# Hybrid S5, convolution and feed-forward layer over prompt and samples

A Trainium2 kernel in Tile, and a series of changes to it. Each change is traced through the code, then its result is given.

The kernel normalizes 1024 prompt rows and 8 sample rows into eight transposed high/low pairs `xn`, and runs each weight product as three TensorE matmuls per K tile and column chunk over such pairs, into PSUM tag "mm" except for the `w_ff_out` product of the last feed-forward block, which uses "ms". The S5 branch walks eight blocks in a software pipeline: `coef` builds coefficient tiles, `s1` projects, `s2` scans on VectorE and `s3` forms outputs; the branch's inputs pass through DRAM tile `ud`, and the outputs of `s3` through `gd` and `gds`. A gated unit `mg` and a 31-tap convolution with layer norm are then merged in `pw`, and `w_out`, a blocked feed-forward and a final norm follow. SBUF pools hold tagged slots (21 of "a"; 8 "gy", 8 "mg" and 6 "b" in `pb`), and PSUM holds two "mm" and two "ms" slots. Data dependencies and slot releases order the engines, and each tag admits its tiles in code order.

## The inputs

The reference program's inputs, by name, type and shape:

~~~text
x_prompt: float32 [1, 1024, 1024]
x_sample: float32 [8, 1, 1024]
state_ssm_re: float32 [1, 8, 32, 64]
state_ssm_im: float32 [1, 8, 32, 64]
state_conv: float32 [1, 8, 30, 512]
g_mix: float32 [1, 1024]
w_in: float32 [1, 1024, 3584]
ssm_a_re: float32 [1, 32, 64]
ssm_a_im: float32 [1, 32, 64]
ssm_log_dt: float32 [1, 32]
ssm_b_re: float32 [1, 32, 64, 16]
ssm_b_im: float32 [1, 32, 64, 16]
ssm_c_re: float32 [1, 32, 16, 64]
ssm_c_im: float32 [1, 32, 16, 64]
ssm_d: float32 [1, 512]
w_glu: float32 [1, 512, 2048]
conv_w: float32 [1, 31, 512]
conv_b: float32 [1, 512]
conv_ln_g: float32 [1, 512]
conv_ln_b: float32 [1, 512]
w_pw: float32 [1, 512, 1024]
w_out: float32 [1, 1024, 1024]
g_ffn: float32 [1, 1024]
w_ff_in: float32 [1, 1024, 5632]
w_ff_out: float32 [1, 2816, 1024]
g_final: float32 [1024]
~~~

## The kernel

This version passes the check below.

~~~python
from contextlib import ExitStack
import concourse.bass as bass
import concourse.tile as tile
from concourse import mybir
from concourse.masks import make_identity
from concourse._compat import with_exitstack
F32 = mybir.dt.float32
F32R = mybir.dt.float32r
I32 = mybir.dt.int32
AF = mybir.ActivationFunctionType
ALU = mybir.AluOpType
MUL, ADD, SUB, MAXI, MINI = ALU.mult, ALU.add, ALU.subtract, ALU.max, ALU.min
P = 128
D = 1024
G = 32
NS = 64
TOK = 1032
MAGIC = 12582912.0
SIN_C = (-0.1666666716337204, 0.00833333283662796, -0.00019841086759697646,
         2.7536436846276047e-06, -2.4079518823327817e-08)
EXP_C = (1.0, 0.5, 0.1666666716337204, 0.04166635125875473, 0.008333282545208931,
         0.0013941391371190548, 0.0001990792661672458)
TWO_PI = (6.28125, 0.0019354820251464844, -1.7484555314695172e-07)
LN2 = (0.693145751953125, 1.428606765330187e-06)
PI = 3.1415927410125732
GELU_A = 1.5957691216057308
GELU_B = 0.07135481627159509
class S5:
    def __init__(self, tc, pool, ps, ins, ident, zi, zd):
        self.tc, self.nc, self.sp, self.ps = tc, tc.nc, pool, ps
        self.ident, self.zi, self.zd = ident, zi, zd
        self.tp = self.bp = None
        self.E, self.M, self.Q, self.cosi, self.st = {}, {}, {}, {}, {}
        (self.sre, self.sim, self.a_re, self.a_im, self.log_dt, self.b_re, self.b_im,
         self.c_re, self.c_im, self.d) = ins
    def t(self, shape, name, tag=None, bufs=1, dt=F32):
        if name[0] == "~":
            return self.tp.tile(shape, dt, name=name[1:], tag=name[1:], bufs=bufs)
        return (self.sp if self.bp is None else self.bp).tile(shape, dt, name=name, tag=tag or name, bufs=bufs)
    def exp(self, out, x, n):
        V = self.nc.vector
        xc = self.t([P, n], "~ex_x", bufs=1)
        V.tensor_scalar(xc, x, -87.0, 88.0, MAXI, MINI)
        m = self.t([P, n], "~ex_m", bufs=1)
        V.tensor_scalar(m, xc, 1.4426950408889634, MAGIC, MUL, ADD)
        V.tensor_scalar(m, m, -MAGIC, None, ADD)
        V.scalar_tensor_tensor(xc, m, -LN2[0], xc, MUL, ADD)
        V.scalar_tensor_tensor(xc, m, -LN2[1], xc, MUL, ADD)
        V.tensor_scalar(m, m, MAGIC, 127.0, ADD, ADD)
        e = self.t([P, n], "~ex_e", bufs=1, dt=I32)
        V.tensor_scalar(e, m.bitcast(I32), 23, None, ALU.logical_shift_left)
        p = self.t([P, n], "~ex_p", bufs=1)
        V.tensor_scalar(p, xc, EXP_C[6], None, MUL)
        for k in range(5, -1, -1):
            V.scalar_tensor_tensor(p, p, EXP_C[k], xc, ADD, MUL)
        V.scalar_tensor_tensor(out, p, 1.0, e.bitcast(F32), ADD, MUL)
    def cmul(self, o_re, o_im, ar, ai, br, bi, shape):
        V = self.nc.vector
        n = 1
        for s in shape:
            n *= s
        t1 = self.t([P, n], "~cm1", bufs=1)
        t2 = self.t([P, n], "~cm2", bufs=1)
        if len(shape) == 2:
            t1 = t1.rearrange("p (a b) -> p a b", a=shape[0])
            t2 = t2.rearrange("p (a b) -> p a b", a=shape[0])
        V.tensor_tensor(t1, ar, br, MUL)
        V.tensor_tensor(t2, ai, bi, MUL)
        V.tensor_tensor(o_re, t1, t2, SUB)
        V.tensor_tensor(t1, ar, bi, MUL)
        V.tensor_tensor(t2, ai, br, MUL)
        V.tensor_tensor(o_im, t1, t2, ADD)
    def load_a(self, dma):
        self.an = self.t([G, 2, 2, NS], "~an")
        self.ldt = self.t([P, G], "~ldt")
        dma.dma_start(self.ldt, self.log_dt[0:1, :].to_broadcast([P, G]))
        for i, a in enumerate((self.a_re, self.a_im)):
            dma.dma_start(self.an[:, i], a[0][:, None, :].to_broadcast([G, 2, NS]))
    def load_b(self, dma):
        self.cn = []
        for i, c in enumerate((self.c_re, self.c_im)):
            t = self.t([P, 4, 2, NS], "~cn", bufs=2)
            src = c[0].rearrange("(q g) c p -> (g c) q p", q=4)
            for r in range(2):
                dma.dma_start(t[:, :, r], src)
            self.cn.append(t)
        self.B = []
        for i, b in enumerate((self.b_re, self.b_im)):
            t = self.t([P, G, 16], f"B{i}")
            dma.dma_start(t[0:64], b[0].rearrange("g p c -> p g c"))
            dma.dma_start(t[64:128], t[0:64])
            self.B.append(t)
        self.dn = self.t([16, 512], "dn")
        dma.dma_start(self.dn, self.d[0:1, :].to_broadcast([16, 512]))
        self.h0n = self.t([P, 2, 3, NS], "~h0n")
        for i, h in enumerate((self.sre, self.sim, self.sre)):
            dma.dma_start(self.h0n[:, :, i], h[0].rearrange("(q s) g p -> (s g) q p", q=2))
    def prep(self):
        nc, V, A, T = self.nc, self.nc.vector, self.nc.scalar, self.nc.tensor
        ident = self.ident
        ps = self.ps.tile([P, 512], F32, name="pa", tag="ms")
        for i in range(2):
            T.transpose(ps[:, i * G:(i + 1) * G], self.an[:, i].rearrange("g a p -> g (a p)"), ident[:G, :G])
        aa = self.t([P, 2, G], "~aa")
        V.tensor_copy(aa.rearrange("p a g -> p (a g)"), ps[:, :2 * G])
        are, aim = aa[:, 0], aa[:, 1]
        dt = self.t([P, G], "~dt")
        self.exp(dt, self.ldt, G)
        th = self.t([P, 240], "~th")
        V.tensor_tensor(th[:, 0:G], dt, aim, MUL)
        tp = th[:, 0:G].rearrange("p (b i) -> p b i", i=4)
        to = th[:, 128:144].rearrange("p (b i) -> p b i", i=2)
        V.tensor_scalar(to[0:64], tp[0:64, :, 0:2], 8.0, None, MUL)
        V.tensor_scalar(to[64:128], tp[64:128, :, 2:4], 8.0, None, MUL)
        for k in range(1, 7):
            if k < 4:
                V.tensor_scalar(th[:, k * G:(k + 1) * G], th[:, 0:G], float(2 ** k), None, MUL)
            V.tensor_scalar(th[:, 128 + 16 * k:144 + 16 * k], th[:, 128:144], float(2 ** k), None, MUL)
        n = 240
        m = self.t([P, n], "~sc_m")
        V.tensor_scalar(m, th, 0.15915494309189535, MAGIC, MUL, ADD)
        V.tensor_scalar(m, m, -MAGIC, None, ADD)
        for c in TWO_PI:
            V.scalar_tensor_tensor(th, m, -c, th, MUL, ADD)
        y = self.t([P, 2, n], "~sc_y")
        m2 = self.t([P, n], "~sc_m2")
        V.tensor_scalar(m, th, -1.0, PI, MUL, ADD)
        V.scalar_tensor_tensor(m2, th, -1.0, th, MUL, MAXI)
        V.tensor_tensor(y[:, 1], m, th, MINI)
        V.tensor_scalar(y[:, 0], m2, -1.0, PI / 2, MUL, ADD)
        V.tensor_scalar(m, th, -1.0, -PI, MUL, ADD)
        V.tensor_tensor(y[:, 1], m, y[:, 1], MAXI)
        yf = y.rearrange("p a n -> p (a n)")
        z = self.t([P, 2 * n], "~sc_z")
        V.tensor_tensor(z, yf, yf, MUL)
        cs = self.t([P, 2, n], "~cs")
        q = cs.rearrange("p a n -> p (a n)")
        V.tensor_scalar(q, z, SIN_C[4], None, MUL)
        for k in range(3, -1, -1):
            V.scalar_tensor_tensor(q, q, SIN_C[k], z, ADD, MUL)
        V.scalar_tensor_tensor(q, q, 1.0, yf, ADD, MUL)
        ee = self.t([P, 4, G], "~ee")
        V.tensor_tensor(ee[:, 0], dt, are, MUL)
        for k in range(1, 4):
            V.tensor_scalar(ee[:, k], ee[:, 0], float(2 ** k), None, MUL)
        mag = self.t([P, 4, G], "mag")
        self.exp(mag.rearrange("p k g -> p (k g)"), ee.rearrange("p k g -> p (k g)"), 4 * G)
        self.mag = mag
        pw = self.t([P, 2, 9, G], "pw")
        nc.gpsimd.memset(pw[:, 0, 0], 1.0)
        nc.gpsimd.memset(pw[:, 1, 0], 0.0)
        for k in range(4):
            for r in range(2):
                V.tensor_tensor(pw[:, r, 2 ** k], mag[:, k], cs[:, r, k * G:(k + 1) * G], MUL)
        self.cmul(pw[:, 0, 3], pw[:, 1, 3], pw[:, 0, 1], pw[:, 1, 1], pw[:, 0, 2], pw[:, 1, 2], [G])
        b4 = [pw[:, r, 4:5].to_broadcast([P, 3, G]) for r in range(2)]
        self.cmul(pw[:, 0, 5:8], pw[:, 1, 5:8], pw[:, 0, 1:4], pw[:, 1, 1:4], b4[0], b4[1], [3, G])
        self.pw = pw
        den = self.t([P, G], "~den")
        q2 = self.t([P, 2, G], "~q2")
        t1, t2, t3, t4 = (self.t([P, G], f"~qt{i}") for i in range(4))
        nr = self.t([P, G], "~nr")
        V.tensor_tensor(t1, are, are, MUL)
        V.tensor_tensor(t2, aim, aim, MUL)
        V.tensor_tensor(t1, t1, t2, ADD)
        V.reciprocal(den, t1)
        V.tensor_scalar(nr, pw[:, 0, 1], -1.0, None, ADD)
        V.tensor_tensor(t1, nr, are, MUL)
        V.tensor_tensor(t2, pw[:, 1, 1], aim, MUL)
        V.tensor_tensor(t3, pw[:, 1, 1], are, MUL)
        V.tensor_tensor(t4, nr, aim, MUL)
        V.tensor_tensor(t1, t1, t2, ADD)
        V.tensor_tensor(t3, t3, t4, SUB)
        V.tensor_tensor(q2[:, 0], t1, den, MUL)
        V.tensor_tensor(q2[:, 1], t3, den, MUL)
        pr = self.t([P, 2, 8, G], "~pr")
        for i in range(8):
            nc.gpsimd.tensor_copy(pr[:, :, i], pw[:, :, 7 - i])
        qq = self.t([P, 2, 8, G], "~qq")
        qb = [q2[:, r:r + 1].to_broadcast([P, 8, G]) for r in range(2)]
        self.cmul(qq[:, 0], qq[:, 1], pr[:, 0], pr[:, 1], qb[0], qb[1], [8, G])
        self.C1 = self.t([P, 8, G], "C1")
        self.C2 = self.t([P, 8, G], "C2")
        A.copy(self.C1[0:64], qq[0:64, 0])
        A.copy(self.C1[64:128], qq[64:128, 1])
        A.mul(self.C2[0:64], qq[0:64, 1], -1.0)
        A.copy(self.C2[64:128], qq[64:128, 0])
        self.D1 = self.t([P, 8, G], "D1")
        self.D2 = self.t([P, 8, G], "D2")
        A.copy(self.D1[0:64], pw[0:64, 0, 1:9])
        A.mul(self.D1[64:128], pw[64:128, 1, 1:9], -1.0)
        A.mul(self.D2[0:64], pw[0:64, 1, 1:9], -1.0)
        A.mul(self.D2[64:128], pw[64:128, 0, 1:9], -1.0)
        self.ei = self.t([P, 1, G], "ei")
        A.mul(self.ei[0:64, 0], pw[0:64, 1, 1], -1.0)
        A.copy(self.ei[64:128, 0], pw[64:128, 1, 1])
        ec = self.t([P, 2, 16, 16], "ec")
        es = self.t([P, 2, 16, 16], "es")
        self.ec, self.es = ec, es
        nc.gpsimd.memset(ec[:, :, :, 0:1], 1.0)
        nc.gpsimd.memset(es[:, :, :, 0:1], 0.0)
        tt = [self.t([P, 2, 16, 8], f"~dt{i}") for i in range(4)]
        cf = cs[:, :, 128:240].rearrange("p a (k g) -> p a k g", g=16)
        for k in range(4):
            w = 2 ** k
            if k < 3:
                cb, sb_ = (cf[:, r, k:k + 5:4][:, :, :, None].to_broadcast([P, 2, 16, w]) for r in range(2))
                es_ = slice(0, 2)
            else:
                cb, sb_ = (cf[:, r, k:k + 1][:, :, :, None].to_broadcast([P, 1, 16, w]) for r in range(2))
                es_ = slice(0, 1)
            lo, hi = slice(0, w), slice(w, 2 * w)
            ta, tb, tc_, td = (t[:, es_, :, 0:w] for t in tt)
            V.tensor_tensor(ta, ec[:, es_, :, lo], cb, MUL)
            V.tensor_tensor(tb, es[:, es_, :, lo], sb_, MUL)
            V.tensor_tensor(tc_, ec[:, es_, :, lo], sb_, MUL)
            V.tensor_tensor(td, es[:, es_, :, lo], cb, MUL)
            V.tensor_tensor(ec[:, es_, :, hi], ta, tb, SUB)
            V.tensor_tensor(es[:, es_, :, hi], tc_, td, ADD)
        self.C = []
        for i in range(2):
            ps = self.ps.tile([P, 512], F32, name="pc", tag="ms")
            for q_ in range(4):
                T.transpose(ps[:, q_ * P:(q_ + 1) * P], self.cn[i][:, q_].rearrange("p a s -> p (a s)"), ident)
            t = self.t([P, G, 16], f"CT{i}")
            A.copy(t.rearrange("p g c -> p (g c)"), ps)
            self.C.append(t)
        self.Cc = self.t([P, G, 16], "Cc")
        A.copy(self.Cc[0:64], self.C[0][0:64])
        A.mul(self.Cc[64:128], self.C[1][64:128], -1.0)
        V.tensor_tensor(self.dn.rearrange("p (g c) -> p g c", g=G),
                        self.dn.rearrange("p (g c) -> p g c", g=G),
                        ident[0:16, None, 0:16].to_broadcast([16, G, 16]), MUL)
        ps = self.ps.tile([P, 512], F32, name="ph", tag="ms")
        for r in range(2):
            for q_ in range(2):
                T.transpose(ps[:, (2 * r + q_) * P:(2 * r + q_ + 1) * P],
                            self.h0n[:, q_, r:r + 2].rearrange("p a s -> p (a s)"), ident)
        self.h0 = self.t([P, 2, 8, G], "h0")
        A.copy(self.h0.rearrange("p r s g -> p (r s g)"), ps)
        self.xs = self.t([P, G, 8], "xs")
        self.hf = self.t([P, G], "hf")
    def coef(self, m):
        nc, V, A, T, SY = self.nc, self.nc.vector, self.nc.scalar, self.nc.tensor, self.nc.sync
        def build(out, s1, s2, k1, k2, gs):
            tmp = self.t([P, 4, 8, 16], "tmp", bufs=1)
            a = [s[:, gs, None, :].to_broadcast([P, 4, 8, 16]) for s in (s1, s2)]
            c = [k[:, :, gs].rearrange("p i g -> p g i")[:, :, :, None].to_broadcast([P, 4, 8, 16])
                 for k in (k1, k2)]
            V.tensor_tensor(out, a[0], c[0], MUL)
            V.tensor_tensor(tmp, a[1], c[1], MUL)
            V.tensor_tensor(out, out, tmp, ADD)
        pk = self.ps.tile([P, 512], F32, name="pk", tag="ms")
        for h in range(2):
            b = 2 * m + h
            gs = slice(4 * b, 4 * b + 4)
            W = self.t([P, 4, 8, 16], "W", bufs=1)
            build(W, self.B[0], self.B[1], self.C1, self.C2, gs)
            Wf = W.rearrange("p g i c -> p g (i c)")
            pe = self.ps.tile([P, 512], F32, name="pe", tag="ms")
            for g in range(4):
                T.transpose(pe[:, g * P:(g + 1) * P], Wf[:, g], self.ident)
                T.matmul(pk[:, 64 * h + g * 16:64 * h + (g + 1) * 16], Wf[:, g], self.Cc[:, 4 * b + g],
                         start=True, stop=False)
                T.matmul(pk[:, 64 * h + g * 16:64 * h + (g + 1) * 16], self.zd,
                         self.dn[:, (4 * b + g) * 16:(4 * b + g + 1) * 16], start=False, stop=True)
            E = self.t([P, 4, P], "E", bufs=2)
            A.copy(E.rearrange("p g s -> p (g s)"), pe)
            self.E[b] = E
        kv = self.t([P, 8, 16], "kv", bufs=1)
        A.copy(kv.rearrange("p g c -> p (g c)"), pk[:, :128])
        M = [self.t([P, 4, 8, 16], "M", bufs=4) for _ in range(2)]
        for h in range(2):
            self.M[2 * m + h] = M[h]
            nc.gpsimd.tensor_copy(M[h][:, :, 7], kv[:, 4 * h:4 * h + 4])
        for q in range(2):
            pm = self.ps.tile([P, 512], F32, name="pm", tag="ms")
            ks = range(4 * q, 4 * q + 4) if q == 0 else range(4, 7)
            for i, k in enumerate(ks):
                s = 7 - k
                T.matmul(pm[:, i * P:(i + 1) * P], self.zi[:, 16 * s:16 * s + P],
                         kv.rearrange("p g c -> p (g c)"), start=True, stop=True)
            n = len(ks)
            pv = pm[:, :n * P].rearrange("p (k g c) -> p g k c", k=n, g=8)
            for h in range(2):
                A.copy(M[h][:, :, 4 * q:4 * q + n], pv[:, 4 * h:4 * h + 4])
        pc = self.t([P, 3, 4, 8, 16], "pc", bufs=1)
        sl = slice(4 * m, 4 * m + 4)
        e1 = [e[:, 0, sl, None, :].to_broadcast([P, 4, 8, 16]) for e in (self.ec, self.es)]
        e2 = [e[:, 1, sl, 0:8][:, :, :, None].to_broadcast([P, 4, 8, 16]) for e in (self.ec, self.es)]
        V.tensor_tensor(pc[:, 0], e1[0], e2[0], MUL)
        V.tensor_tensor(pc[:, 2], e1[1], e2[1], MUL)
        V.tensor_tensor(pc[:, 1], e1[0], e2[1], MUL)
        V.tensor_tensor(pc[:, 0], pc[:, 0], pc[:, 2], SUB)
        V.tensor_tensor(pc[:, 2], e1[1], e2[0], MUL)
        V.tensor_tensor(pc[:, 1], pc[:, 1], pc[:, 2], ADD)
        A.mul(pc[:, 2], pc[:, 1], -1.0)
        pv = pc.rearrange("p s (b i) x y -> p s b (i x y)", i=2)
        for h in range(2):
            b = 2 * m + h
            gs = slice(4 * b, 4 * b + 4)
            t = self.t([P, 2, 4, P], "cosi", bufs=2)
            for hi_ in range(2):
                d = t[:, :, 2 * hi_:2 * hi_ + 2].rearrange("p s i n -> p s (i n)")
                SY.dma_start(d[0:64], pv[64 * hi_:64 * hi_ + 64, 0:2, h])
                SY.dma_start(d[64:128], pv[64 * hi_:64 * hi_ + 64, 0:3:2, h])
            self.cosi[b] = t
            Q = self.t([P, 4, 8, 16], "Q", bufs=2)
            build(Q, self.C[0], self.C[1], self.D1, self.D2, gs)
            self.Q[b] = Q
    def swap(self, dst, src):
        self.nc.sync.dma_start(dst[0:64], src[64:128])
        self.nc.sync.dma_start(dst[64:128], src[0:64])
    def s1(self, b, U):
        A, T = self.nc.scalar, self.nc.tensor
        E = self.E.pop(b)
        X = self.t([P, 4, P], "X", tag="XY", bufs=6)
        Y = self.t([P, 4, P], "Y", tag="XY", bufs=6)
        self.st[b] = (X, Y, U)
        for h in range(2):
            px = self.ps.tile([P, 512], F32, name="px", tag="ms")
            for g in range(2):
                T.matmul(px[:, g * 136:g * 136 + 136], E[:, 2 * h + g], U[:, 2 * h + g, 0:136],
                         start=True, stop=True)
            pv = px[:, :272].rearrange("p (g n) -> p g n", g=2)
            A.copy(X[:, 2 * h:2 * h + 2], pv[:, :, 8:136])
            A.copy(self.xs[:, 4 * b + 2 * h:4 * b + 2 * h + 2], pv[:, :, 0:8])
        self.swap(Y, X)
    def s2(self, b):
        V = self.nc.vector
        X, Y, _ = self.st[b]
        co, si = self.cosi[b][:, 0], self.cosi[b][:, 1]
        V.tensor_tensor(X, X, co, MUL)
        V.tensor_tensor(Y, Y, si, MUL)
        V.tensor_tensor(X, X, Y, ADD)
        for g in range(4):
            r8 = self.mag[:, 3, 4 * b + g:4 * b + g + 1].to_broadcast([P, P])
            V.tensor_tensor_scan(Y[:, g], r8, X[:, g], 0.0, MUL, ADD)
        self.swap(X, Y)
    def s3(self, b, gy_dma):
        nc, V, A, T = self.nc, self.nc.vector, self.nc.scalar, self.nc.tensor
        gs = slice(4 * b, 4 * b + 4)
        X, Y, U = self.st.pop(b)
        cosi = self.cosi.pop(b)
        co, si = cosi[:, 0], cosi[:, 1]
        M, Q = self.M.pop(b), self.Q.pop(b)
        V.tensor_tensor(Y, Y, co, MUL)
        V.tensor_tensor(X, X, si, MUL)
        H = self.t([P, 4, 136], "H", bufs=2)
        nc.gpsimd.memset(H[:, :, 0:1], 0.0)
        V.tensor_tensor(H[:, :, 1:128], Y[:, :, 0:127], X[:, :, 0:127], SUB)
        V.tensor_tensor(self.hf[:, gs], Y[:, :, 127], X[:, :, 127], SUB)
        nc.gpsimd.tensor_copy(H[:, :, 128:136], self.h0[:, 0, :, gs].rearrange("p s g -> p g s"))
        gy = self.t([P, 4, 136], "gy", bufs=2)
        Mf = M.rearrange("p g k c -> p g (k c)")
        Qf = Q.rearrange("p g k c -> p g (k c)")
        for h in range(2):
            py = self.ps.tile([P, 512], F32, name="py", tag="ms")
            for g in range(2):
                o = py[:, g * 136:g * 136 + 136]
                T.matmul(o, Qf[:, 2 * h + g], H[:, 2 * h + g], start=True, stop=False)
                T.matmul(o, Mf[:, 2 * h + g], U[:, 2 * h + g, 8:144], start=False, stop=True)
            o = py[:, :272]
            z = gy[:, 2 * h:2 * h + 2].rearrange("p g n -> p (g n)")
            A.activation(z, o, AF.Square)
            V.scalar_tensor_tensor(z, z, GELU_A / GELU_B, o, ADD, MUL)
            A.activation(z, z, AF.Sigmoid, scale=GELU_B)
            V.tensor_tensor(z, z, o, MUL)
        gy_dma(b, gy)
    def finish(self, rep, imp, res, ims):
        nc, V, A, T = self.nc, self.nc.vector, self.nc.scalar, self.nc.tensor
        ps = self.ps.tile([P, 512], F32, name="pf", tag="ms")
        T.transpose(ps[:G, :P], self.hf, self.ident)
        fo = self.t([G, P], "fo", tag="XY", bufs=6)
        A.copy(fo, ps[:G, :P])
        nc.sync.dma_start(rep[0, 0], fo[:, 0:64])
        nc.sync.dma_start(imp[0, 0], fo[:, 64:128])
        hn = self.t([P, 8, G], "hn", tag="XY", bufs=6)
        h2 = self.t([P, 8, G], "h2", tag="XY", bufs=6)
        V.tensor_tensor(hn, self.h0[:, 0], self.pw[:, 0, 1:2].to_broadcast([P, 8, G]), MUL)
        V.tensor_tensor(h2, self.h0[:, 1], self.ei[:, 0:1].to_broadcast([P, 8, G]), MUL)
        V.tensor_tensor(hn, hn, h2, ADD)
        V.tensor_tensor(hn, hn, self.xs.rearrange("p g s -> p s g"), ADD)
        ps = self.ps.tile([P, 512], F32, name="pf2", tag="ms")
        hv = hn.rearrange("p s g -> p (s g)")
        for q_ in range(2):
            T.transpose(ps[:, q_ * P:(q_ + 1) * P], hv[:, q_ * P:(q_ + 1) * P], self.ident)
        so = self.t([P, 2, P], "so", tag="XY", bufs=6)
        A.copy(so.rearrange("p q n -> p (q n)"), ps[:, :256])
        nc.sync.dma_start(res[0].rearrange("(q s) g p -> (s g) q p", q=2), so[:, :, 0:64])
        nc.sync.dma_start(ims[0].rearrange("(q s) g p -> (s g) q p", q=2), so[:, :, 64:128])
EPS = 1e-6
CH = 344
DFF = 2816
CW = 31
@with_exitstack
def hybrid_step(ctx: ExitStack, tc: tile.TileContext, x_prompt, x_sample, state_ssm_re, state_ssm_im,
                state_conv, g_mix, w_in, ssm_a_re, ssm_a_im, ssm_log_dt, ssm_b_re, ssm_b_im,
                ssm_c_re, ssm_c_im, ssm_d, w_glu, conv_w, conv_b, conv_ln_g, conv_ln_b, w_pw, w_out,
                g_ffn, w_ff_in, w_ff_out, g_final,
                y_p, y_s, re_p, im_p, conv_p, re_s, im_s, conv_s):
    nc = tc.nc
    V, A, T, GP, SY = nc.vector, nc.scalar, nc.tensor, nc.gpsimd, nc.sync
    w_in, w_glu, w_pw, w_out = w_in[0], w_glu[0], w_pw[0], w_out[0]
    w_ff_in, w_ff_out = w_ff_in[0], w_ff_out[0]
    xk = x_prompt[0].rearrange("(j k) d -> k j d", k=8)
    yk = y_p[0].rearrange("(j k) d -> k j d", k=8)
    xsm, ysm = x_sample[:, 0, :], y_s[:, 0, :]
    cp = ctx.enter_context(tc.tile_pool(name="cp", bufs=1))
    wp = ctx.enter_context(tc.tile_pool(name="wp", bufs=2))
    pa = ctx.enter_context(tc.tile_pool(name="pa", bufs=NA))
    mm = ctx.enter_context(tc.tile_pool(name="mm", bufs=2, space=bass.MemoryType.PSUM))
    ms = ctx.enter_context(tc.tile_pool(name="ms", bufs=2, space=bass.MemoryType.PSUM))
    dp = ctx.enter_context(tc.tile_pool(name="dp", bufs=1, space=bass.MemoryType.DRAM))
    ud = dp.tile([512, TOK], F32, name="ud")
    gd = dp.tile([P, G, P], F32, name="gd")
    gds = dp.tile([512, 8], F32, name="gds")
    uid = [0]
    def nm(s):
        uid[0] += 1
        return f"{s}_{uid[0]}"
    def sa(name, shape=(P, TOK), dt=F32):
        return pa.tile(list(shape), dt, name=nm(name), tag="a")
    def sb(name, shape=(P, TOK), dt=F32, tag="b"):
        return pb.tile(list(shape), dt, name=nm(name), tag=tag, bufs=NBT[tag])
    def hp():
        return tc.high_priority(offset=HPO)
    def c3(ap):
        return ap.rearrange("p (c n) -> p c n", c=3)
    def wload(src, r0, kt, c0, pool=None):
        with hp():
            raw = wp.tile([P, kt, P], F32, name=nm("wr"), tag="wr")
            SY.dma_start(raw, src[r0:r0 + kt * P, c0:c0 + P].rearrange("(t p) m -> p t m", p=P))
            hi = wp.tile([P, kt, P], F32R, name=nm("wh"), tag="wh")
            lo = wp.tile([P, kt, P], F32R, name=nm("wl"), tag="wl")
            A.copy(hi, raw)
            V.tensor_tensor(lo, raw, hi.bitcast(F32), SUB)
        return hi, lo
    def mpsum():
        return mm.tile([P, 3, 512], F32, name=nm("mm"), tag="mm")
    def mtile(w, acts, first=True, last=True, pt=None, chunks=(0, 1, 2)):
        hi, lo = w
        n = len(acts)
        for k in range(n):
            ah, al = acts[k]
            for i, (ww, aa) in enumerate(((hi, ah), (hi, al), (lo, ah))):
                for c in chunks:
                    T.matmul(pt[:, c, :CH], ww[:, k], aa[:, c * CH:(c + 1) * CH],
                             start=(k == 0 and i == 0), stop=(k == n - 1 and i == 2))
    def lin(src, c0, acts, r0=0):
        w = wload(src, r0, len(acts), c0)
        pt = mpsum()
        mtile(w, acts, pt=pt)
        return pt[:, :, :CH]
    def split(src, hi, lo, g=None):
        if g is None:
            A.copy(hi, src)
            V.tensor_tensor(lo, src, hi.bitcast(F32), SUB)
        else:
            A.mul(hi, src, g)
            V.scalar_tensor_tensor(lo, src, g, hi.bitcast(F32), MUL, SUB)
    def rsqrt(ss, n, scale, r=P):
        v = cp.tile([P, 9], F32, name=nm("rv"), tag="rv", bufs=2)[:r, :n]
        y = cp.tile([P, 9], I32, name=nm("ry"), tag="ry", bufs=3)[:r, :n]
        t = cp.tile([P, 9], F32, name=nm("rt"), tag="rt", bufs=2)[:r, :n]
        V.tensor_scalar(v, ss, scale, EPS, MUL, ADD)
        V.tensor_scalar(y, v.bitcast(I32), -0.5, 1597463007.0, MUL, ADD)
        f = y.bitcast(F32)
        for _ in range(3):
            V.tensor_tensor(t, f, f, MUL)
            V.tensor_tensor(t, t, v, MUL)
            V.tensor_scalar(t, t, -0.5, 1.5, MUL, ADD)
            V.tensor_tensor(f, f, t, MUL)
        return f
    ident = cp.tile([P, P], F32, name="ident")
    make_identity(nc, ident)
    ones = cp.tile([P, P], F32, name="ones")
    GP.memset(ones, 1.0)
    e5, e5t, est = ExitStack(), ExitStack(), ExitStack()
    sp = e5.enter_context(tc.tile_pool(name="s5p", bufs=1))
    tp = e5t.enter_context(tc.tile_pool(name="s5t", bufs=1))
    px = est.enter_context(tc.tile_pool(name="px", bufs=7))
    groups = ((0, 1, 2), (3, 4, 5), (6, 7, 8))
    xt = [None] * 9
    def load_x(k):
        xt[k] = px.tile([P, D], F32, name=nm("xt"), tag="xt")
        if k < 8:
            SY.dma_start(xt[k], xk[k])
        else:
            SY.dma_start(xt[k][0:8], xsm)
    for k in groups[0]:
        load_x(k)
    gv = cp.tile([28, P], F32, name="gv")
    for r0, src, n in ((0, g_mix, 8), (8, g_ffn, 8), (16, conv_b, 4), (20, conv_ln_g, 4), (24, conv_ln_b, 4)):
        A.dma_start(gv[r0:r0 + n], src[0].rearrange("(r p) -> r p", p=P))
    w01 = [wload(w_in, 0, 8, P * m) for m in range(2)]
    for gr in groups[1:]:
        for k in gr:
            load_x(k)
    pt = ms.tile([P, 512], F32, name="pgv", tag="ms")
    T.transpose(pt[:, :28], gv, ident[:28, :28])
    gt = cp.tile([P, 28], F32, name="gt")
    V.tensor_copy(gt, pt[:, :28])
    gmx, gff, cbt, lng, lnb = (gt[:, a:b] for a, b in ((0, 8), (8, 16), (16, 20), (20, 24), (24, 28)))
    xn = [(sa("xh", dt=F32R), sa("xl", dt=F32R)) for _ in range(8)]
    def norm_group(gr):
        n = len(gr)
        ss = cp.tile([P, 3], F32, name=nm("ss"), tag="ss", bufs=2)
        if 8 in gr:
            GP.memset(ss, 1.0)
        junk = sa("junk", (P, D))
        for i, k in enumerate(gr):
            r = P if k < 8 else 8
            A.activation(junk[:r], xt[k][:r], AF.Square, accum_out=ss[:r, i:i + 1])
        f = rsqrt(ss, n, 1.0 / D)
        for i, k in enumerate(gr):
            r = P if k < 8 else 8
            V.tensor_scalar(xt[k][:r], xt[k][:r], f[:r, i:i + 1], None, MUL)
        w = sum(P if k < 8 else 8 for k in gr)
        c0 = gr[0] * P
        for kt in range(8):
            pt = ms.tile([P, 512], F32, name=nm("ptr"), tag="ms")
            for i, k in enumerate(gr):
                r = P if k < 8 else 8
                T.transpose(pt[:, i * P:i * P + r], xt[k][:r, kt * P:(kt + 1) * P], ident[:r, :r])
            h, l = xn[kt]
            split(pt[:, :w], h[:, c0:c0 + w], l[:, c0:c0 + w], gmx[:, kt:kt + 1])
    def u_out(m, z):
        ut = sa("ut")
        with hp():
            A.copy(c3(ut), z)
        GP.dma_start(ud[m * P:(m + 1) * P], ut)
    up = [mpsum() for _ in range(2)]
    for c, gr in enumerate(groups):
        norm_group(gr)
        for m in range(2):
            mtile(w01[m], xn, pt=up[m], chunks=(c,))
    for m in range(2):
        u_out(m, up[m][:, :, :CH])
    for m in range(2, 4):
        u_out(m, lin(w_in, m * P, xn))
    zi = cp.tile([P, 240], F32, name="zi")
    GP.memset(zi, 0.0)
    GP.tensor_copy(zi[:, :P], ident)
    zd = cp.tile([16, P], F32, name="zd")
    GP.memset(zd, 0.0)
    GP.tensor_copy(zd[:, 112:128], ident[0:16, 0:16])
    est.close()
    s5 = S5(tc, sp, ms, (state_ssm_re, state_ssm_im, ssm_a_re, ssm_a_im, ssm_log_dt, ssm_b_re, ssm_b_im,
                         ssm_c_re, ssm_c_im, ssm_d), ident, zi, zd)
    s5.tp = tp
    s5.load_a(GP)
    s5.load_b(GP)
    s5.prep()
    e5t.close()
    bp = ctx.enter_context(ExitStack())
    s5.bp = bp.enter_context(tc.tile_pool(name="s5b", bufs=1, reuse_waits="tile"))
    def gy_dma(b, gy):
        SY.dma_start(gd[:, 4 * b:4 * b + 4], gy[:, :, 0:128])
        SY.dma_start(gds[64 * b:64 * b + 64].rearrange("(g c) s -> c g s", g=4), gy[0:16, :, 128:136])
    def load_u(m):
        U = s5.bp.tile([P, 8, 144], F32, name=nm("U"), tag="U", bufs=2)
        GP.memset(U[:, :, 0:8], 0.0)
        GP.memset(U[:, :, 136:144], 0.0)
        um = ud[m * P:(m + 1) * P]
        for k in range(8):
            SY.dma_start(U[16 * k:16 * k + 16, :, 8:136],
                         um[:, P * k:P * k + P].rearrange("(g c) j -> c g j", g=8))
        SY.dma_start(U[112:128, :, 0:8], um[:, D:].rearrange("(g c) s -> c g s", g=8))
        SY.dma_start(U[0:16, :, 136:144], um[:, D:].rearrange("(g c) s -> c g s", g=8))
        return U
    s5.coef(0)
    U = None
    for t in range(10):
        if t < 8:
            if t % 2 == 0:
                U = load_u(t // 2)
            s5.s1(t, U[:, 4 * (t % 2):4 * (t % 2) + 4])
        if 1 <= t < 9:
            s5.s2(t - 1)
        if t >= 2:
            s5.s3(t - 2, gy_dma)
        if t % 2 == 1 and t < 7:
            s5.coef(t // 2 + 1)
    s5.finish(re_p, im_p, re_s, im_s)
    bp.close()
    e5.close()
    cc = []
    for m in range(4):
        z = lin(w_in, 1024 + m * P, xn)
        sg = sa("sg")
        with hp():
            A.activation(c3(sg), z, AF.Sigmoid)
        z = lin(w_in, 512 + m * P, xn)
        c = sa("c")
        with hp():
            V.tensor_tensor(c3(c), z, c3(sg), MUL)
        cc.append(c)
    pb = ctx.enter_context(tc.tile_pool(name="pb", bufs=1, reuse_waits="tile"))
    gy = []
    for m in range(4):
        t = sb("gyt")
        for g in range(8):
            SY.dma_start(t[16 * g:16 * g + 16, :D].rearrange("c (k j) -> c k j", k=8),
                         gd[:, 8 * m + g].rearrange("(k c) j -> c k j", k=8))
        SY.dma_start(t[:, D:], gds[m * P:(m + 1) * P])
        h, l = sb("gyh", dt=F32R, tag="gy"), sb("gyl", dt=F32R, tag="gy")
        split(t, h, l)
        gy.append((h, l))
    mg = []
    for m in range(8):
        z = lin(w_in, 1536 + m * P, xn)
        t = sb("mg", tag="mg")
        with hp():
            A.activation(c3(t), z, AF.Sigmoid)
        z = lin(w_glu, D + m * P, gy)
        sg = sa("ysg")
        with hp():
            A.activation(c3(sg), z, AF.Sigmoid)
            V.tensor_tensor(t, t, sg, MUL)
        z = lin(w_glu, m * P, gy)
        with hp():
            V.tensor_tensor(c3(t), z, c3(t), MUL)
        mg.append(t)
    cwn = cp.tile([CW, 512], F32, name="cwn")
    A.dma_start(cwn, conv_w[0])
    pt = ms.tile([P, 512], F32, name="pcw", tag="ms")
    for m in range(4):
        T.transpose(pt[:, m * CW:(m + 1) * CW], cwn[:, m * P:(m + 1) * P], ident[:CW, :CW])
    cw = cp.tile([P, 4, CW], F32, name="cw")
    A.copy(cw.rearrange("p m i -> p (m i)"), pt[:, :4 * CW])
    scn = sb("scn", (120, 2, 512))
    A.dma_start(scn, state_conv[0].rearrange("(q s) i c -> (s i) q c", q=2))
    A.dma_start(conv_s[0][:, 0:CW - 2], state_conv[0][:, 1:CW - 1])
    ncv = ms.tile([P, 512], F32, name="ncv", tag="ms")
    for m in range(4):
        tq = sb("tq", (P, 40))
        A.copy(tq[:, :32].rearrange("p (j k) -> p k j", j=4),
               cc[m][:, :D].rearrange("p (k j) -> p k j", k=8)[:, :, 124:128])
        A.copy(tq[:, 32:40], cc[m][:, D:])
        T.transpose(ncv[:40, m * P:(m + 1) * P], tq, ident)
    nco = sb("nco", (40, 512))
    A.copy(nco, ncv[:40])
    SY.dma_start(conv_p[0, 0], nco[2:32])
    SY.dma_start(conv_s[0][:, CW - 2], nco[32:40])
    acc = []
    for m in range(4):
        c = cc[m]
        a = sb("acc")
        cv = c[:, :D].rearrange("p (k j) -> p k j", k=8)
        av = a[:, :D].rearrange("p (k j) -> p k j", k=8)
        V.tensor_scalar(a[:, :D], c[:, :D], cw[:, m, CW - 1:CW], cbt[:, m:m + 1], MUL, ADD)
        for s in range(1, CW):
            ja, b = divmod(s, 8)
            w = cw[:, m, CW - 1 - s:CW - s]
            o = av[:, b:8, ja:P]
            V.scalar_tensor_tensor(o, cv[:, 0:8 - b, 0:P - ja], w, o, MUL, ADD)
            if b:
                o = av[:, 0:b, ja + 1:P]
                V.scalar_tensor_tensor(o, cv[:, 8 - b:8, 0:P - ja - 1], w, o, MUL, ADD)
        pt = ms.tile([P, 512], F32, name=nm("psc"), tag="ms")
        for q in range(2):
            T.transpose(pt[:, q * 120:(q + 1) * 120], scn[:, q, m * P:(m + 1) * P], ident[:120, :120])
        pr = cp.tile([P, 8, CW - 1], F32, name=nm("pr"), tag="pr", bufs=1)
        rd = cp.tile([P, 8], F32, name=nm("rd"), tag="rd", bufs=2)
        V.tensor_tensor(pr, pt[:, :240].rearrange("p (s i) -> p s i", s=8),
                        cw[:, m:m + 1, 0:CW - 1].to_broadcast([P, 8, CW - 1]), MUL)
        V.tensor_reduce(rd, pr, mybir.AxisListType.X, ADD)
        V.scalar_tensor_tensor(rd, c[:, D:], cw[:, m, CW - 1:CW], rd, MUL, ADD)
        V.tensor_scalar(a[:, D:], rd, cbt[:, m:m + 1], None, ADD)
        acc.append(a)
    def stat_rstd(ssq, scale, rb):
        pt = ms.tile([P, 512], F32, name=nm("pst"), tag="ms")
        for k in range(9):
            r = P if k < 8 else 8
            T.matmul(pt[:r, k:k + 1], ssq[:, k * P:k * P + r], ones[:, 0:1], start=True, stop=True)
        st = cp.tile([P, 9], F32, name=nm("st"), tag="st", bufs=2)
        GP.memset(st[:, 8:9], 1.0)
        V.tensor_copy(st[:, 0:8], pt[:, 0:8])
        V.tensor_copy(st[0:8, 8:9], pt[0:8, 8:9])
        f = rsqrt(st, 9, scale)
        for q in range(3):
            pt = ms.tile([P, 512], F32, name=nm("prb"), tag="ms")
            ks = range(4 * q, min(4 * q + 4, 9))
            for k in ks:
                r = P if k < 8 else 8
                dg = cp.tile([P, P], F32, name=nm("dg"), tag="dg", bufs=2)
                V.tensor_scalar(dg[:r, :r], ident[:r, :r], f[:r, k:k + 1], None, MUL)
                T.matmul(pt[:, (k - 4 * q) * P:(k - 4 * q) * P + r], ones[:r, :], dg[:r, :r],
                         start=True, stop=True)
            w = 512 if q < 2 else 8
            A.copy(rb[:, 512 * q:512 * q + w], pt[:, :w])
        return rb
    s = sa("lns")
    V.tensor_tensor(s, acc[0], acc[1], ADD)
    V.tensor_tensor(s, s, acc[2], ADD)
    V.tensor_tensor(s, s, acc[3], ADD)
    mu = sa("mu")
    for c in range(3):
        pt = ms.tile([P, 512], F32, name=nm("pmu"), tag="ms")
        T.matmul(pt[:, :CH], ones, s[:, c * CH:(c + 1) * CH], start=True, stop=True)
        A.mul(mu[:, c * CH:(c + 1) * CH], pt[:, :CH], 1.0 / 512)
    sq = sa("lnq")
    for m in range(4):
        V.tensor_tensor(acc[m], acc[m], mu, SUB)
        if m == 0:
            A.activation(sq, acc[m], AF.Square)
        else:
            A.activation(s, acc[m], AF.Square)
            V.tensor_tensor(sq, sq, s, ADD)
    rb = stat_rstd(sq, 1.0 / 512, sa("rb"))
    ch = []
    for m in range(4):
        a = acc[m]
        V.scalar_tensor_tensor(a, a, lng[:, m:m + 1], rb, MUL, MUL)
        sg = sa("csg")
        A.activation(sg, a, AF.Sigmoid, bias=lnb[:, m:m + 1])
        V.scalar_tensor_tensor(a, a, lnb[:, m:m + 1], sg, ADD, MUL)
        h, l = sb("cah", dt=F32R, tag="gy"), sb("cal", dt=F32R, tag="gy")
        split(a, h, l)
        ch.append((h, l))
    gb = {}
    def gate_b(m):
        z = lin(w_in, 2560 + m * P, xn)
        gb[m] = sb("gb")
        with hp():
            A.activation(c3(gb[m]), z, AF.Sigmoid)
    mh = []
    def pw(m):
        z = lin(w_pw, m * P, ch)
        with hp():
            V.tensor_tensor(c3(gb[m]), z, c3(gb[m]), MUL)
        V.tensor_tensor(mg[m], mg[m], gb[m], ADD)
        h, l = sa("mh", dt=F32R), sa("ml", dt=F32R)
        split(mg[m], h, l)
        mh.append((h, l))
    for m in range(4):
        gate_b(m)
    for m in range(4):
        gate_b(m + 4)
        pw(m)
    for m in range(4, 8):
        pw(m)
    x1, xg = [], []
    sq = sb("ssq")
    for m in range(8):
        with hp():
            xc = wp.tile([P, 8, P], F32, name=nm("xc"), tag="wr")
            SY.dma_start(xc, x_prompt[0][:, m * P:(m + 1) * P].rearrange("(j k) d -> j k d", k=8))
        xcs = cp.tile([8, P], F32, name=nm("xcs"), tag="xcs", bufs=2)
        SY.dma_start(xcs, xsm[:, m * P:(m + 1) * P])
        xT = sb("xT")
        for q in range(3):
            pt = ms.tile([P, 512], F32, name=nm("pxt"), tag="ms")
            if q < 2:
                for i in range(4):
                    T.transpose(pt[:, i * P:(i + 1) * P], xc[:, 4 * q + i], ident)
                A.copy(xT[:, 512 * q:512 * q + 512], pt)
            else:
                T.transpose(pt[:, :8], xcs, ident[:8, :8])
                A.copy(xT[:, D:], pt[:, :8])
        z = lin(w_out, m * P, mh)
        x = sb("x1", tag="mg")
        with hp():
            V.tensor_tensor(c3(x), z, c3(xT), ADD)
        x1.append(x)
        if m == 0:
            A.activation(sq, x, AF.Square)
        else:
            A.activation(xT, x, AF.Square)
            V.tensor_tensor(sq, sq, xT, ADD)
        h, l = sb("xgh", dt=F32R, tag="gy"), sa("xgl", dt=F32R)
        split(x, h, l, gff[:, m:m + 1])
        xg.append((h, l))
    rb = stat_rstd(sq, 1.0 / D, sb("rb"))
    def ff_in(n):
        z = lin(w_ff_in, n * P, xg)
        g1, s1 = sb("g1"), sb("s1")
        with hp():
            V.tensor_tensor(c3(g1), z, c3(rb), MUL)
        A.activation(s1, g1, AF.Sigmoid)
        V.tensor_tensor(g1, g1, s1, MUL)
        z = lin(w_ff_in, DFF + n * P, xg)
        with hp():
            V.tensor_tensor(c3(s1), z, c3(rb), MUL)
        V.tensor_tensor(g1, g1, s1, MUL)
        h, l = sa("fh", dt=F32R), sa("fl", dt=F32R)
        split(g1, h, l)
        return h, l
    blocks = FBLK
    starts = [sum(blocks[:i]) for i in range(len(blocks))]
    hid = [ff_in(n) for n in range(blocks[0])]
    for b in range(len(blocks)):
        nxt = []
        last = b == len(blocks) - 1
        if not last:
            nxt.append(ff_in(starts[b + 1]))
            if b == len(blocks) - 2:
                nxt += [ff_in(starts[b + 1] + i) for i in range(1, blocks[b + 1])]
            for m in range(8):
                z = lin(w_ff_out, m * P, hid, r0=starts[b] * P)
                with hp():
                    V.tensor_tensor(c3(x1[m]), z, c3(x1[m]), ADD)
            nxt += [ff_in(starts[b + 1] + i) for i in range(len(nxt), blocks[b + 1])]
            hid = nxt
    gf = wp.tile([P, D], F32, name="gf", tag="wr")
    SY.dma_start(gf, g_final[None, :].to_broadcast([P, D]))
    nb = blocks[-1]
    wl = []
    for m in range(8):
        raw = wp.tile([P, nb, P], F32, name=nm("wr"), tag="wr")
        SY.dma_start(raw, w_ff_out[starts[-1] * P:, m * P:(m + 1) * P].rearrange("(t p) m -> p t m", p=P))
        if m % 2 == 0:
            hh, ll = sa("wlh", (P, 2, nb, P), F32R), sb("wll", (P, 2, nb, P), F32R)
        h, l = hh[:, m % 2], ll[:, m % 2]
        A.copy(h, raw)
        V.tensor_tensor(l, raw, h.bitcast(F32), SUB)
        wl.append((h, l))
    for gr in groups:
        c0 = gr[0] * P
        w = sum(P if k < 8 else 8 for k in gr)
        for m in range(8):
            pt = ms.tile([P, 512], F32, name=nm("pfo"), tag="ms")
            for k in range(nb):
                for i, (a, b) in enumerate(((0, 0), (0, 1), (1, 0))):
                    T.matmul(pt[:, :w], wl[m][a][:, k], hid[k][b][:, c0:c0 + w],
                             start=(k == 0 and i == 0), stop=(k == nb - 1 and i == 2))
            with hp():
                V.tensor_tensor(x1[m][:, c0:c0 + w], pt[:, :w], x1[m][:, c0:c0 + w], ADD)
        for k in gr:
            r = P if k < 8 else 8
            pt = mpsum()
            for m in range(8):
                T.transpose(pt[:r, m // 4, (m % 4) * P:(m % 4 + 1) * P], x1[m][:, k * P:k * P + r], ident)
            yo = sb("yo", (P, D))
            ss = cp.tile([P, 3], F32, name=nm("ss"), tag="ss", bufs=2)
            A.activation(yo[:r].rearrange("p (a b) -> p a b", a=2), pt[:r, 0:2], AF.Square,
                         accum_out=ss[:r, 0:1])
            f = rsqrt(ss[:r, 0:1], 1, 1.0 / D, r)
            V.scalar_tensor_tensor(yo[:r].rearrange("p (a b) -> p a b", a=2), pt[:r, 0:2], f[:r, 0:1],
                                   gf[:r].rearrange("p (a b) -> p a b", a=2), MUL, MUL)
            SY.dma_start(yk[k] if k < 8 else ysm, yo[:r])
NA = 21
NBT = {"gy": 8, "mg": 8, "b": 6}
HPO = 3000
FBLK = [5, 5, 5, 4, 3]
_INS = ['x_prompt', 'x_sample', 'state_ssm_re', 'state_ssm_im', 'state_conv', 'g_mix', 'w_in', 'ssm_a_re',
        'ssm_a_im', 'ssm_log_dt', 'ssm_b_re', 'ssm_b_im', 'ssm_c_re', 'ssm_c_im', 'ssm_d', 'w_glu', 'conv_w',
        'conv_b', 'conv_ln_g', 'conv_ln_b', 'w_pw', 'w_out', 'g_ffn', 'w_ff_in', 'w_ff_out', 'g_final']
_OUTS = [(1, 1024, 1024), (8, 1, 1024), (1, 1, 32, 64), (1, 1, 32, 64), (1, 1, 30, 512),
         (1, 8, 32, 64), (1, 8, 32, 64), (1, 8, 30, 512)]
def kernel(**inputs):
    import numpy as _np
    import concourse.bacc as _bacc
    from concourse.bass_utils import run_bass_kernel_spmd as _run
    nc = _bacc.Bacc("TRN2", target_bir_lowering=False, num_devices=1)
    arrays, args = {}, []
    for name in _INS:
        a = _np.ascontiguousarray(inputs[name])
        arrays[f"in_{name}_dram"] = a
        args.append(nc.dram_tensor(f"in_{name}_dram", a.shape, mybir.dt.from_np(a.dtype), kind="ExternalInput").ap())
    for i, shape in enumerate(_OUTS):
        args.append(nc.dram_tensor(f"out_{i}_dram", shape, F32, kind="ExternalOutput").ap())
    with tile.TileContext(nc, schedule_with_timeline_sim=True) as tc:
        hybrid_step(tc, *args)
    r = _run(nc, [arrays], core_ids=[0])
    return tuple(r.results[0][f"out_{i}_dram"] for i in range(len(_OUTS)))
~~~

## The check

Each version is built for the chip and then run in the instruction-level simulator with its race detector on. The run must end, and the outputs must be finite and agree with the reference within bounds. A version can fail by a data race (a PSUM bank conflict among them), a semaphore race, a deadlock, NaN or inf, wrong values, a read of memory that it has not written, or a refusal by the build. The simulator fills memory that was never written with NaN and refuses most reads of bytes that still belong to an earlier tile. Tile gives a tile its slot at its first write; tiles of one tag take their slots in the order in which the code first writes them, while other ready work may be reordered; a deadlock over slots is found when the kernel is built.

## Change 1, to the kernel above

~~~diff
--- before.py
+++ after.py
@@ -639,7 +639,7 @@
                cc[m][:, :D].rearrange("p (k j) -> p k j", k=8)[:, :, 124:128])
         A.copy(tq[:, 32:40], cc[m][:, D:])
         T.transpose(ncv[:40, m * P:(m + 1) * P], tq, ident)
-    nco = sb("nco", (40, 512))
+    nco = sb("nco", (40, 512), tag="mg")
     A.copy(nco, ncv[:40])
     SY.dma_start(conv_p[0, 0], nco[2:32])
     SY.dma_start(conv_s[0][:, CW - 2], nco[32:40])
@@ -719,6 +719,21 @@
         h, l = sb("cah", dt=F32R, tag="gy"), sb("cal", dt=F32R, tag="gy")
         split(a, h, l)
         ch.append((h, l))
+    mg = []
+    for m in range(8):
+        z = lin(w_in, 1536 + m * P, xn)
+        t = sb("mg", tag="mg")
+        with hp():
+            A.activation(c3(t), z, AF.Sigmoid)
+        z = lin(w_glu, D + m * P, gy)
+        sg = sa("ysg")
+        with hp():
+            A.activation(c3(sg), z, AF.Sigmoid)
+            V.tensor_tensor(t, t, sg, MUL)
+        z = lin(w_glu, m * P, gy)
+        with hp():
+            V.tensor_tensor(c3(t), z, c3(t), MUL)
+        mg.append(t)
     gb = {}
     def gate_b(m):
         z = lin(w_in, 2560 + m * P, xn)
@@ -861,7 +876,7 @@
         args.append(nc.dram_tensor(f"in_{name}_dram", a.shape, mybir.dt.from_np(a.dtype), kind="ExternalInput").ap())
     for i, shape in enumerate(_OUTS):
         args.append(nc.dram_tensor(f"out_{i}_dram", shape, F32, kind="ExternalOutput").ap())
-    with tile.TileContext(nc, schedule_with_timeline_sim=True) as tc:
+    with tile.TileContext(nc) as tc:
         hybrid_step(tc, *args)
     r = _run(nc, [arrays], core_ids=[0])
     return tuple(r.results[0][f"out_{i}_dram"] for i in range(len(_OUTS)))
~~~

The change moves `nco` to tag "mg", builds `mg` a second time after the `ch` loop while keeping the first loop, and drops `schedule_with_timeline_sim=True`. Two things are to be checked: whether the "gy" slots that `cah` and `cal` take can be freed by the added loop's reads of `gy` without that loop waiting on them, and whether the first eight `mg` tiles free their slots for `nco` and the second eight.

Tag "gy" has eight slots, filled by four `gyh`/`gyl` pairs, and the four `cah`/`cal` pairs need the same eight. The last read of `gy` is now `lin(w_glu, m * P, gy)` at m = 7 of the added loop. That loop reads `w_in`, `w_glu`, `xn` and `gy`, none of them made from `ch`. Its `ysg` tiles follow the four `csg` tiles in tag "a", but `csg` is written and consumed before `split(a, h, l)`, and 16 `xn`, `rb` and four `csg` make 21. In "mm", "wr", "wh" and "wl" the loop precedes `gate_b` and `pw`. It finishes while `cah` waits, and then frees all eight slots.

A first-loop `mg` tile is last touched by `V.tensor_tensor(c3(t), z, c3(t), MUL)` in its own turn, because `mg = []` rebinds the name before `pw`. `nco` takes one freed slot, and seven second tiles take the others. The eighth takes the slot of `nco` after its two stores, which need only `ncv`, built from `tq` and `cc`. The repeated arithmetic gives `pw` the same values.

Verdict: it passes the check.

Result: the version passed the check.

## Change 2, to the kernel above

~~~diff
--- before.py
+++ after.py
@@ -629,7 +629,7 @@
         T.transpose(pt[:, m * CW:(m + 1) * CW], cwn[:, m * P:(m + 1) * P], ident[:CW, :CW])
     cw = cp.tile([P, 4, CW], F32, name="cw")
     A.copy(cw.rearrange("p m i -> p (m i)"), pt[:, :4 * CW])
-    scn = sb("scn", (120, 2, 512))
+    scn = sb("scn", (120, 2, 512), tag="mg")
     A.dma_start(scn, state_conv[0].rearrange("(q s) i c -> (s i) q c", q=2))
     A.dma_start(conv_s[0][:, 0:CW - 2], state_conv[0][:, 1:CW - 1])
     ncv = ms.tile([P, 512], F32, name="ncv", tag="ms")
@@ -639,7 +639,7 @@
                cc[m][:, :D].rearrange("p (k j) -> p k j", k=8)[:, :, 124:128])
         A.copy(tq[:, 32:40], cc[m][:, D:])
         T.transpose(ncv[:40, m * P:(m + 1) * P], tq, ident)
-    nco = sb("nco", (40, 512))
+    nco = sb("nco", (40, 512), tag="mg")
     A.copy(nco, ncv[:40])
     SY.dma_start(conv_p[0, 0], nco[2:32])
     SY.dma_start(conv_s[0][:, CW - 2], nco[32:40])
~~~

The change allocates `scn` and `nco` under tag "mg" instead of the default tag "b". Two things are to be checked: whether `scn` can get one of the eight "mg" slots without waiting on a `pw` call that itself needs `acc` and so `scn`, and whether `nco`, next in that tag, gets a slot without holding up work that must run before a "mg" slot is freed.

Tag "mg" has eight slots, and the `mg` loop fills all eight before `scn` is written by `A.dma_start(scn, ...)`. Each `mg[m]` is last read in `pw(m)`, by `V.tensor_tensor(mg[m], mg[m], gb[m], ADD)` and `split(mg[m], h, l)`. `pw(0)` starts from `lin(w_pw, m * P, ch)`. `ch` comes from `acc` after layer-norm sums over whole tiles, beginning with `V.tensor_tensor(s, acc[0], acc[1], ADD)`. The columns `a[:, D:]` come from `rd`, `rd` from `pr`, and `pr` from `psc`, which is filled by `T.transpose(..., scn[:, q, m * P:(m + 1) * P], ...)`.

`nco` stands behind `scn` in "mg", so it waits as well. `ncv` then keeps one "ms" slot. The other would be enough for `psc`, `pmu`, `pst` and `prb`, each read out before the next, but the first write of `psc` needs `scn`.

The circle is closed: `scn` waits for one of eight "mg" slots, the slot waits for `pw(0)`, `pw(0)` for `ch`, `ch` for all four `acc`, and `acc` for `scn`.

Verdict: it deadlocks.

Result: the version deadlocked.

~~~text
DeadlockException: Deadlock detected!
Tile xcs_427_5534 (needed by I-5535, InstDMACopy from kernel.py::751) is waiting for a slot of tag 'xcs' of pool 'cp' (bufs=2); all of that tag's slots are held by xcs_401_5321, xcs_414_5427.
Tile scn_253_3859 (needed by I-3860, InstDMACopy from kernel.py::633) is waiting for a slot of tag 'mg' of pool 'pb' (bufs=8); all of that tag's slots are held by mg_145_2561, mg_159_2732, mg_173_2903, mg_187_3074, mg_201_3245, mg_215_3416, mg_229_3587, mg_243_3758.
Tile gb_325_4519 (needed by I-4520, InstActivation from kernel.py::727) is waiting for a slot of tag 'b' of pool 'pb' (bufs=6); all of that tag's slots are held by acc_259_3883, acc_263_3951, acc_267_4019, acc_271_4087, gb_315_4357, gb_320_4438.
[cut]
~~~

## Change 3, to the kernel above

~~~diff
--- before.py
+++ after.py
@@ -191,7 +191,7 @@
         A.mul(self.D1[64:128], pw[64:128, 1, 1:9], -1.0)
         A.mul(self.D2[0:64], pw[0:64, 1, 1:9], -1.0)
         A.mul(self.D2[64:128], pw[64:128, 0, 1:9], -1.0)
-        self.ei = self.t([P, 1, G], "ei")
+        self.ei = self.t([P, 2, G], "ei")
         A.mul(self.ei[0:64, 0], pw[0:64, 1, 1], -1.0)
         A.copy(self.ei[64:128, 0], pw[64:128, 1, 1])
         ec = self.t([P, 2, 16, 16], "ec")
@@ -269,7 +269,7 @@
             self.E[b] = E
         kv = self.t([P, 8, 16], "kv", bufs=1)
         A.copy(kv.rearrange("p g c -> p (g c)"), pk[:, :128])
-        M = [self.t([P, 4, 8, 16], "M", bufs=4) for _ in range(2)]
+        M = [self.t([P, 4, 8, 16], "M", bufs=3) for _ in range(2)]
         for h in range(2):
             self.M[2 * m + h] = M[h]
             nc.gpsimd.tensor_copy(M[h][:, :, 7], kv[:, 4 * h:4 * h + 4])
@@ -629,17 +629,17 @@
         T.transpose(pt[:, m * CW:(m + 1) * CW], cwn[:, m * P:(m + 1) * P], ident[:CW, :CW])
     cw = cp.tile([P, 4, CW], F32, name="cw")
     A.copy(cw.rearrange("p m i -> p (m i)"), pt[:, :4 * CW])
-    scn = sb("scn", (120, 2, 512))
+    scn = sb("scn", (120, 2, 512), tag="mg")
     A.dma_start(scn, state_conv[0].rearrange("(q s) i c -> (s i) q c", q=2))
     A.dma_start(conv_s[0][:, 0:CW - 2], state_conv[0][:, 1:CW - 1])
     ncv = ms.tile([P, 512], F32, name="ncv", tag="ms")
     for m in range(4):
-        tq = sb("tq", (P, 40))
+        tq = sb("tq", (P, 40), tag="mg")
         A.copy(tq[:, :32].rearrange("p (j k) -> p k j", j=4),
                cc[m][:, :D].rearrange("p (k j) -> p k j", k=8)[:, :, 124:128])
         A.copy(tq[:, 32:40], cc[m][:, D:])
         T.transpose(ncv[:40, m * P:(m + 1) * P], tq, ident)
-    nco = sb("nco", (40, 512))
+    nco = sb("nco", (40, 512), tag="mg")
     A.copy(nco, ncv[:40])
     SY.dma_start(conv_p[0, 0], nco[2:32])
     SY.dma_start(conv_s[0][:, CW - 2], nco[32:40])
@@ -861,7 +861,7 @@
         args.append(nc.dram_tensor(f"in_{name}_dram", a.shape, mybir.dt.from_np(a.dtype), kind="ExternalInput").ap())
     for i, shape in enumerate(_OUTS):
         args.append(nc.dram_tensor(f"out_{i}_dram", shape, F32, kind="ExternalOutput").ap())
-    with tile.TileContext(nc, schedule_with_timeline_sim=True) as tc:
+    with tile.TileContext(nc) as tc:
         hybrid_step(tc, *args)
     r = _run(nc, [arrays], core_ids=[0])
     return tuple(r.results[0][f"out_{i}_dram"] for i in range(len(_OUTS)))
~~~

The change widens `ei`, cuts tag "M" to three buffers, moves `scn`, `tq` and `nco` to tag "mg", and drops `schedule_with_timeline_sim=True`. Two things are to be checked: whether `scn`, `tq` and `nco` can get "mg" slots without waiting on `pw` calls that need `acc`, and whether `coef(1)` can write its second `M` without its `pm` tiles holding the "ms" slots that `s3(0)` needs.

In "mg", `scn`, four `tq` and `nco` now follow eight `mg` tiles, which `pw` reads last. `pw(0)` needs `ch`, so all of `acc`, and the sample columns of `acc` need `scn`: this circle cannot open. It lies later in the work, though. The `mg` loop multiplies by `gy`, loaded from `gd` and `gds`, which `gy_dma` fills from `s3`. The S5 pipeline must run first.

There `coef(0)` takes two of three "M" slots and the first `M` of `coef(1)` takes the third. The second `M` waits for `s3(0)` to read the first tile of `coef(0)` through `Mf`. In `coef(1)` each of two `pm` tiles is read by `A.copy(M[h][:, :, 4 * q:4 * q + n], ...)` for both h, and h = 1 writes the missing `M`. Both `pm` therefore keep both "ms" slots.

Next in "ms" come two `px` of `s1(2)`, then `py` of `s3(0)`. `px` waits for a `pm`, `pm` for `M`, `M` for `s3(0)`, `s3(0)` for `py`, and `py` stands behind `px`. The pipeline stops there.

Verdict: it deadlocks.

Result: the version deadlocked.

~~~text
DeadlockException: Deadlock detected!
Tile xcs_427_5534 (needed by I-5535, InstDMACopy from kernel.py::751) is waiting for a slot of tag 'xcs' of pool 'cp' (bufs=2); all of that tag's slots are held by xcs_401_5321, xcs_414_5427.
Tile U_87_1371 (needed by I-1372, InstMemset from kernel.py::563) is waiting for a slot of tag 'U' of pool 's5b' (bufs=2); all of that tag's slots are held by U_85_1030, U_86_1168.
Tile H_1409 (needed by I-1410, InstMemset from kernel.py::350) is waiting for a slot of tag 'H' (without tag= or offset=, a tile's tag is its name) of pool 's5b' (bufs=2); all of that tag's slots are held by H_1206, H_1257.
[cut]
~~~

## Change 4, to the kernel above

~~~diff
--- before.py
+++ after.py
@@ -639,7 +639,7 @@
                cc[m][:, :D].rearrange("p (k j) -> p k j", k=8)[:, :, 124:128])
         A.copy(tq[:, 32:40], cc[m][:, D:])
         T.transpose(ncv[:40, m * P:(m + 1) * P], tq, ident)
-    nco = sb("nco", (40, 512))
+    nco = sb("nco", (40, 512), tag="mg")
     A.copy(nco, ncv[:40])
     SY.dma_start(conv_p[0, 0], nco[2:32])
     SY.dma_start(conv_s[0][:, CW - 2], nco[32:40])
@@ -861,7 +861,7 @@
         args.append(nc.dram_tensor(f"in_{name}_dram", a.shape, mybir.dt.from_np(a.dtype), kind="ExternalInput").ap())
     for i, shape in enumerate(_OUTS):
         args.append(nc.dram_tensor(f"out_{i}_dram", shape, F32, kind="ExternalOutput").ap())
-    with tile.TileContext(nc, schedule_with_timeline_sim=True) as tc:
+    with tile.TileContext(nc) as tc:
         hybrid_step(tc, *args)
     r = _run(nc, [arrays], core_ids=[0])
     return tuple(r.results[0][f"out_{i}_dram"] for i in range(len(_OUTS)))
~~~

The change allocates `nco` under tag "mg" instead of "b" and builds the `TileContext` without `schedule_with_timeline_sim=True`. Two things are to be checked: whether a `pw` call can free a "mg" slot for `nco` without depending on `nco` or on a tile queued behind it, and whether the "ms" tiles after `ncv` can proceed while `ncv` keeps one of the two slots until `nco` is copied.

`nco` is the ninth tile of "mg", behind eight `mg` tiles. `pw(0)` frees a slot with its `split(mg[m], h, l)`. It needs `ch`, `gb[0]`, an "mm" slot and two "a" slots, and 16 `xn` plus `mh` and `ml` make 18 of 21. `ch` comes from `acc`, whose inputs are `cc`, `cw`, `cbt` and `scn`. Tag "b" now runs four `gyt`, `scn`, four `tq`, four `acc`, eight `gb`, so `nco` blocks none of them. Behind `nco` in "mg" stand only the eight `x1` tiles, which follow `pw` and which `pw` does not read.

`ncv` is filled from the `tq` tiles and keeps one "ms" slot until `A.copy(nco, ncv[:40])`. Before `pw(0)` the other slot serves four `psc`, three `pmu`, one `pst` and three `prb`. Each is emptied by its own reader: the product into `pr`, `A.mul(mu...)`, the copies to `st`, or `A.copy(rb...)`. None needs a second "ms" tile alive, and `gate_b` and `pw` use "mm".

After `pw(0)`, `nco` takes the slot, `ncv` is released, and two stores release `nco` for `x1`.

Verdict: it passes the check.

Result: the version passed the check.
